# A change to a kernel

A Trainium2 kernel in Tile. Each change is traced through the code before it is run; then its result is given, and at the end why.

## The inputs

From the reference program:

~~~python
D_MODEL = 1024
BATCH = 1
SEQ = 1024
DEPTH = 2
N_MIXERS = 2
HEAD_DIM_A = 64
DIL_GROUPS = ((128, 1), (512, 4), (2048, 16))
HEADS_PER_GROUP_A = 6
N_HEADS_A = HEADS_PER_GROUP_A * len(DIL_GROUPS)
WIDTH_A = N_HEADS_A * HEAD_DIM_A
N_BUCKETS = 32
T5_MAX_DISTANCE = 1024
N_HEADS_B = 16
QK_NOPE_DIM = 64
QK_ROPE_DIM = 32
V_HEAD_DIM = 64
Q_LORA_RANK = 256
KV_LORA_RANK = 128
WIDTH_B = N_HEADS_B * V_HEAD_DIM
IN_B = Q_LORA_RANK + KV_LORA_RANK + QK_ROPE_DIM + WIDTH_B
ROPE_THETA = 10000.0
Q_BLOCK = 128
DEPTH_A = (DEPTH + N_MIXERS - 1) // N_MIXERS
DEPTH_B = DEPTH // N_MIXERS
DEEPNORM_ALPHA = (2.0 * DEPTH) ** 0.25
DEEPNORM_BETA = (8.0 * DEPTH) ** -0.25
LN_EPS = 1e-5
RMS_EPS = 1e-6
NEG_INF = -1e30
DA_HEADS = 4
DA_QK_DIM = 64
DA_V_DIM = 2 * DA_QK_DIM
DA_ROT_DIM = DA_QK_DIM // 4
ROPE_THETA_2 = 500000.0
RET_HEADS = 4
RET_QK_DIM = 32
RET_V_DIM = 2 * RET_QK_DIM
RET_THETA = 10000.0
RET_CHUNK = 128
POOL_GROUPS = 4
POOL_DIM = 64
IN_WIDTH = 2560
D_FF = 2816
def setup_inputs(seed=0):
    out = dict(first_inputs(seed))
    for name, value in second_inputs(seed + 1).items():
        if name != "x":
            out[name + "_2"] = value
    return out
def setup_inputs(seed=0):
    import zlib
    import numpy as np
    out = dict(_drawn_inputs(seed))
    spreads = {}
    factors = {'rel_bias': 8.0, 'ada_b': 8.0, 'b_q_norm': 8.0, 'b_w_uq': 7.866, 'b_kv_norm': 8.0}
    for name, (base, spread) in spreads.items():
        noise = np.random.default_rng([zlib.crc32(name.encode()), seed]).standard_normal(out[name].shape)
        drawn = base * np.exp(spread * noise) if base else spread * noise
        out[name] = __import__('jax').numpy.asarray(drawn.astype(out[name].dtype))
    for name, factor in factors.items():
        out[name] = (out[name] * factor).astype(out[name].dtype)
    return out
~~~

## The kernel

This version passes the check below. Parts that the changes do not touch are left out, as marked.

~~~python
import itertools
import math
from contextlib import ExitStack, contextmanager
import numpy as np
import concourse.bass as bass
import concourse.bacc as bacc
import concourse.tile as tile
from concourse import bass_utils, mybir
from concourse.masks import make_identity
F32 = mybir.dt.float32
F32R = mybir.dt.float32r
I32 = mybir.dt.int32
# ... lines 13 to 17 left out
P = 128
S = 1024
D = 1024
NT = 8
# ... lines 22 to 26 left out
HB = 16
# ... lines 28 to 30 left out
def host_constants():
# ... lines 32 to 50 left out
    pos = np.arange(S, dtype=f)
# ... lines 52 to 86 left out
class UT:
    def __init__(self, k, name):
        self.hi = [k.ut.tile([P, 4, KT, P], F32R, tag=f"uh{h}", name=f"uh{h}_{name}") for h in range(2)]
        self.lo = [k.ut.tile([P, 4, KT, P], F32R, tag=f"ul{h}", name=f"ul{h}_{name}") for h in range(2)]
# ... lines 91 to 94 left out
class Pools:
    def __init__(self, rest, tags):
        self.rest, self.tags = rest, tags
    def tile(self, shape, dtype, **kw):
        return self.tags.get(kw.get("tag"), self.rest).tile(shape, dtype, **kw)
class TagPool:
    def __init__(self, k, ctx, name, bufs, side):
        self.k, self.ctx, self.name, self.bufs, self.side, self.pools = k, ctx, name, bufs, side, {}
    def reserve(self, *tags):
        for t in tags:
            self.pools[t] = self.k.pool(self.ctx, f"{self.name}_{t}", bufs=self.bufs, side=self.side)
    def tile(self, shape, dtype, **kw):
        t = kw.get("tag") or kw["name"]
        if t not in self.pools:
            self.reserve(t)
        return self.pools[t].tile(shape, dtype, **kw)
PASSES = ((1, 0), (0, 0), (0, 1))
class Kern:
    def __init__(self, nc, tc, ins, out):
# ... lines 114 to 117 left out
        self.ps = Pools(None, {})
# ... lines 119 to 122 left out
    def tr(self, *args):
        ins = self.nc.tensor.transpose(*args)
        if self.pin:
            self.tc.keep_in_program_order(ins)
    def nm(self, s):
        self.n += 1
        return f"{s}_{self.n}"
    def pool(self, ctx, name, bufs=1, space=None, side="left"):
        kw = {} if space is None else {"space": space}
        if space != DRAM:
            kw["side"] = side
        return ctx.enter_context(self.tc.tile_pool(name=self.nm(name), bufs=bufs, **kw))
    def tags(self, ctx, name, bufs=1, side="left"):
        return TagPool(self, ctx, name, bufs, side)
    def psum(self, ctx, left="", right=""):
        for side, tags in (("left", left), ("right", right)):
            for t in tags:
                self.ps.tags[t] = self.pool(ctx, "ps" + t, space=PSUM, side=side)
    def pp(self, tag, bufs, shape=None):
        return self.ps.tile(shape or [P, 512], F32, tag=tag, bufs=bufs, name=self.nm(tag))
    def raw(self, shape=None):
        return self.wr.tile(shape or [P, 1024], F32, tag="wr", bufs=5, name=self.nm("wr"))
# ... lines 145 to 152 left out
    def wsplit(self, hi, lo, raw, eng=None, cut=1, act=False):
        (self.nc.scalar.copy if act else self.nc.vector.tensor_copy)(hi, raw)
        n = hi.shape[-1] // cut
        for c in range(cut):
            cs = slice(c * n, (c + 1) * n)
            (eng or self.nc.gpsimd).tensor_tensor(lo[..., cs], raw[..., cs], hi[..., cs].bitcast(F32), OP.subtract)
    def bcast_load(self, dst, row):
        self.nc.sync.dma_start(dst, row.partition_broadcast(P))
    def load_w(self, pool, w, c0, n, kts=KT, tag="w", bufs=None, dve=0, cut=1):
# ... lines 162 to 165 left out
        for k0 in range(0, kts, step):
            m = min(step, kts - k0)
            r = self.raw([P, step, n])
# ... lines 169 to 186 left out
    def gemm_T_half(self, w, ut, half, ps, cols=slice(0, P), kts=range(KT)):
# ... lines 188 to 191 left out
    def gemm_N(self, ps, w, cols, lhs, kts=KT):
# ... lines 193 to 198 left out
    def transposes(self, dst, src, n):
        for k in range(n):
            self.tr(dst[:, k], src[:, k * P:(k + 1) * P], self.ident)
# ... lines 202 to 207 left out
    def rsqrt(self, y, v, pool, src=None, mul=1.0, eps=0.0):
# ... lines 209 to 214 left out
        if v.shape[-1] == 1 and len(v.shape) == 2:
# ... lines 216 to 218 left out
            for _ in range(3):
# ... lines 220 to 223 left out
        for _ in range(3):
# ... lines 225 to 230 left out
    def rms_rstd(self, src, n, eps, junk, pool):
        nc = self.nc
        srcs = src if isinstance(src, list) else [src]
        sums = [pool.tile([P, 1], F32, tag="ss", bufs=4, name=self.nm("ss")) for _ in srcs]
# ... lines 235 to 243 left out
    def setup(self, ctx):
# ... lines 245 to 248 left out
        self.dr = self.pool(ctx, "dram", space=DRAM)
        self.ident = self.cp.tile([P, P], F32, name="ident")
        make_identity(nc, self.ident)
        self.xs = [self.dr.tile([S, D], F32, name=f"xs{j}") for j in range(2)]
        self.modd = self.dr.tile([4, 1024], F32, name="modd")
    def transposed_columns(self, dst, rows_ap, nrow, pool):
# ... lines 255 to 257 left out
        ps = self.pp("t", 2)
        self.tr(ps[:, :nrow], t, self.ident[:nrow, :nrow])
        nc.vector.tensor_copy(dst, ps[:, :nrow])
    def phase_A(self, x_in):
        nc, i = self.nc, self.i
        with ExitStack() as ctx:
# ... lines 264 to 266 left out
            tvd = self.dr.tile([18, 512], F32, name="tvd")
            tbd = self.dr.tile([18, P, 512], F32, name="tbd")
            self.psum(ctx, "tg")
            with ExitStack() as c0:
                tp = self.tags(c0, "a0", side="right")
# ... lines 272 to 296 left out
                for g in range(3):
                    ps = self.pp("x", 3)
                    self.mm(ps[:6, :], rb[:, g * 6:(g + 1) * 6], oh[:, g, :], start=True, stop=True)
                    tvs.append(tp.tile([6, 512], F32, tag="tv", bufs=3, name=self.nm("tv")))
# ... lines 301 to 312 left out
                for kt in range(KT):
                    for j in range(2):
                        r = self.raw()
# ... lines 316 to 319 left out
                        else:
                            nc.vector.scalar_tensor_tensor(acc[:, j], r, cs[:, kt:kt + 1], acc[:, j], OP.mult, OP.add)
                for c0 in (0, WA, 2 * WA):
                    self.ready[c0] = self.load_w(self.wp, i["a_w_in"][0], c0, P, dve=1 - c0)
                mp = self.pp("m", 1, [16, P])
                for c in range(16):
                    self.mm(mp, cz[:, c * 16:c * 16 + 16], acc[:, c // 8, c % 8 * P:(c % 8 + 1) * P],
                            start=(c == 0), stop=(c == 15))
                row = tp.tile([16, P], F32, name="row")
                nc.vector.tensor_copy(row, mp)
                mt = self.pp("t", 2)
                self.tr(mt[:, :16], row, self.ident[:16, :16])
                nc.vector.tensor_tensor(mc, mc, mt[:, :16], OP.add)
                for t in range(4, NT):
                    self.tc.keep_in_program_order(load_x(t))
                for h in range(2):
                    if h:
                        for t in range(4, NT):
                            turn_x(t)
                    for kt in range(KT):
                        xm = tp.tile([P, 512], F32, tag="xm", bufs=4, name=self.nm("xm"))
                        nc.vector.tensor_scalar(xm, xT[h][:, kt], mc[:, 8 + kt:9 + kt], mc[:, kt:kt + 1], OP.mult, OP.add)
                        nc.scalar.activation(ut.hi[h][:, :, kt], xT[h][:, kt], AF.Identity,
                                             bias=mc[:, kt:kt + 1], scale=mc[:, 8 + kt:9 + kt])
                        eng = nc.gpsimd if kt % 3 == 2 else nc.vector
                        eng.tensor_tensor(ut.lo[h][:, :, kt], xm.rearrange("p (t n) -> p t n", n=P),
                                          ut.hi[h][:, :, kt].bitcast(F32), OP.subtract)
                for g in range(3):
                    nc.sync.dma_start(tvd[g * 6:(g + 1) * 6, :], tvs[g])
                    nc.sync.dma_start(tbd[g * 6:(g + 1) * 6],
                                      tvd[g * 6:(g + 1) * 6, None, :].to_broadcast([6, P, 512]))
# ... lines 351 to 360 stand in the diff
            groups = [(hp, g) for hp in range(3) for g in range(3)]
            qkv, os = {}, {}
            fills = [self.dil_project(lp, ut, w_in, *grp, qkv) for grp in groups]
            sgs = {}
            gates = {grp: self.dil_gate(lp, ut, w_in, *grp, sgs) for grp in groups}
            gate_w = lambda hp, g: 3 * WA + g * 384 + hp * P
            self.w_in, self.order = w_in, []
            for hp, g in groups:
                if hp and g == 0:
                    self.order += [gate_w(hp - 1, gg) for gg in range(3)]
                self.order += [j * WA + g * 384 + hp * P for j in range(3)]
            self.order += [gate_w(2, g) for g in range(3)]
            for n, _ in enumerate(fills[0]):
                self.pin = n >= 5
            mods = self.mod_jobs(lp, cs, ((0, 2), (1, 0), (1, 1), (1, 2)))
            more, pend = [], []
            def fill(n):
                while n and more:
                    if next(more[0], self) is self:
                        more.pop(0)
                    else:
                        n -= 1
            def step(job, n):
                if job:
                    job.scores()
                if pend:
                    pend[0].transpose()
                fill(n)
                if pend:
                    pend.pop().values()
                if job:
                    pend.append(job)
            for j, (hp, g) in enumerate(groups):
# ... lines 394 to 402 stand in the diff
                done = 0
                for m, job in enumerate(jobs):
# ... lines 405 to 425 stand in the diff
        w = self.next_w(c0)
        self.next_w(c0, 1)
        ps = [self.pp("g", 2) for _ in range(2)]
        sg = sgs[hp, g] = lp.tile([P, S], F32, tag="sg", bufs=2, name=self.nm("sg"))
        for h in range(2):
            for k0 in (0, 4):
                self.gemm_T_half(w, ut, h, ps[h], kts=range(k0, k0 + 4))
                if k0:
                    th = lp.tile([P, 512], F32, tag="xs", bufs=3, name=self.nm("th"))
                    self.silu2(sg[:, h * 512:(h + 1) * 512], ps[h], th)
                yield
# ... lines 437 to 445 stand in the diff
        nc.sync.dma_start(yT[c0:c0 + P, :], sg)
        yield
    def mod_jobs(self, lp, cs, jobs):
        nc, i = self.nc, self.i
        accs, rows = {}, {}
        def load(slot, layer, part, kt):
            rows[slot, kt] = r = self.raw()
            nc.sync.dma_start(r, i["ada_w"][layer, kt * P:(kt + 1) * P, part * 1024:(part + 1) * 1024])
        def weigh(slot, kt):
            r = rows.pop((slot, kt))
            if kt == 0:
                accs[slot] = r
            acc = accs[slot]
            if kt == 0:
                w = nc.vector.tensor_scalar(acc, r, cs[:, 0:1], None, OP.mult)
            else:
                w = nc.vector.scalar_tensor_tensor(acc, r, cs[:, kt:kt + 1], acc, OP.mult, OP.add)
            self.tc.keep_in_program_order(w)
        def reduce(slot, layer, part):
            ab = self.raw([1, 1024])
            nc.sync.dma_start(ab, i["ada_b"][layer, None, part * 1024:(part + 1) * 1024])
            for q in range(2):
                qs = slice(q * 512, (q + 1) * 512)
                ps = self.pp("t", 2)
                self.mm(ps[:1], self.ones, accs[slot][:, qs], start=True, stop=True)
                if part == 1:
                    nc.vector.scalar_tensor_tensor(ab[:, qs], ps[:1], 1.0, ab[:, qs], OP.add, OP.add)
                else:
                    nc.vector.tensor_tensor(ab[:, qs], ps[:1], ab[:, qs], OP.add)
            nc.sync.dma_start(self.modd[slot, None, :], ab)
        def taps(l):
            rows[l] = self.raw([2 * NCT, 4, P])
            nc.sync.dma_start(rows[l][:, 0:3], i["conv_w_2"][l].rearrange("j (c p) -> c j p", p=P))
            nc.sync.dma_start(rows[l][:, 3], i["conv_b_2"][l].rearrange("(c p) -> c p", p=P))
        def turn(l):
            ps = self.pp("t", 2, [P, 4, P])
            for j in range(4):
                self.tr(ps[:, j, :2 * NCT], rows[l][:, j], self.ident[:2 * NCT, :2 * NCT])
            nc.vector.tensor_copy(self.cw[l], ps[:, :, :2 * NCT])
        self.cw = [self.cp.tile([P, 4, 2 * NCT], F32, name=f"cw{l}") for l in range(2)]
        for slot, job in enumerate(jobs):
            for kt in range(KT + 1):
# ... lines 488 to 491 left out
                yield
            for _ in range(3):
                yield
            reduce(slot, *job)
            yield
        for l in range(2):
            taps(l)
            yield
        for _ in range(3):
            yield
        for l in range(2):
            turn(l)
            yield
    def dil_project(self, lp, ut, w_in, hp, g, res):
        nc = self.nc
        dil = DILS[g]
        c0 = g * 384 + hp * P
# ... lines 509 to 512 left out
        hl = S // dil // 2
        halves = [slice(0, hl), slice(hl, 2 * hl)]
        out = res[hp * 3 + g] = []
        def project(c, h, evac, tag):
            w = self.next_w(c)
            self.next_w(c, 1)
            ps = self.pp(tag, 2)
            for k0 in (0, 4):
                self.gemm_T_half(w, ut, h, ps, kts=range(k0, k0 + 4))
                if k0:
                    evac(h, perm(ps))
                yield
        def tiles(*names):
            return [lp.tile([P, S], F32R, tag=n, bufs=2, name=self.nm(n)) for n in names]
        def split_q(q):
            def evac(h, ps):
                for r, o, t in zip(rows, rows[::-1], q):
                    nc.scalar.copy(flat(t[r])[:, :, halves[h]], ps[r])
                for r, o, t in zip(rows, rows[::-1], q):
                    nc.vector.tensor_tensor(flat(t[o])[:, :, halves[h]], ps[r],
                                            flat(t[r])[:, :, halves[h]].bitcast(F32), OP.subtract)
            return evac
        def split_k(k, low):
            def evac(h, ps):
                for r, t in zip(rows, k):
                    nc.scalar.copy(flat(t[r])[:, :, halves[h]], ps[r])
                for r, o, t, u in zip(rows, rows[::-1], k, low):
                    for d in (r, o):
                        nc.vector.tensor_tensor(flat(u[d])[:, :, halves[h]], ps[r],
                                                flat(t[r])[:, :, halves[h]].bitcast(F32), OP.subtract)
                for r, o, t in zip(rows, rows[::-1], k):
                    nc.scalar.copy(flat(t[o])[:, :, halves[h]], ps[r])
            return evac
        rows = [slice(a * 64, a * 64 + 64) for a in range(2)]
# ... lines 547 to 553 stand in the diff
        for j, h in order if first else sorted(order):
            yield from project(j * WA + c0, h, evacs[j], "t" if first and (j, h) == (2, 0) else "g")
        vh = lp.tile([P, NT, P], F32R, tag="vh", bufs=2, name=self.nm("vh"))
        vl = lp.tile([P, NT, P], F32R, tag="vl", bufs=2, name=self.nm("vl"))
        out.append((vh, vl))
        for h in range(2):
            tp = self.pp("t", 2, [P, 4, P])
            self.transposes(tp, vt[:, h * 512:(h + 1) * 512], 4)
            self.split(vh[:, h * 4:h * 4 + 4], vl[:, h * 4:h * 4 + 4], tp)
        yield
    def dil_batches(self, lp, hp, g, tbd, std, qkv, os):
        nc = self.nc
        dil = DILS[g]
        kern = self
        def perm(ap):
            return ap.rearrange("p (i d) -> p d i", d=dil)
        def flat(ap):
            return ap.rearrange("p (d i) -> p d i", d=dil)
        o = os[hp, g] = lp.tile([P, S], F32, tag="o", bufs=3, name=self.nm("o"))
        class Head:
            def __init__(self, a):
                self.a, self.r0 = a, a * 64
                T = lp.tile([P, 384], F32, tag="T", bufs=2, name=kern.nm("T"))
                src = tbd[g * 6 + hp * 2 + a]
                nc.sync.dma_start(T, bass.AP(src.tensor, src.offset + 127, [[511, P], [1, 384]]))
                if g == 2:
                    nc.vector.memset(T[0:64, 192:256], NEG)
                    nc.vector.memset(T[64:128, 128:192], NEG)
                bat = []
                if g == 0:
                    bat.append((64, 128, [(0, 0, 64), (960, 896, 0)], [T[0:64, 128:256], T[0:64, 64:192]]))
                    for j0 in (1, 3, 5, 7):
                        js = [j for j in (j0, j0 + 1) if j < 8]
                        bat.append((128, 256, [(128 * j - 64, 128 * j - 128, 128 * j) for j in js], [T[:, 64:320]]))
                elif g == 1:
                    for qt in range(2):
                        bs = T[:, 128:384] if qt == 0 else T[:, 0:256]
                        for ph in (0, 2):
                            bat.append((128, 256, [(p * 256 + qt * P, p * 256, p * 256 + qt * P)
                                                   for p in (ph, ph + 1)], [bs]))
                else:
                    for j0 in (0, 4):
                        bat.append((128, 128, [(j * P, j * P, j * P) for j in range(j0, j0 + 4)], [T[:, 128:256]]))
                self.stats = lp.tile([P, 9, 2], F32, tag="stats", bufs=2, name=kern.nm("stats"))
# ... lines 598 to 601 left out
                for n, b in enumerate(bat):
                    self.jobs.append(Job(self, col, n == len(bat) - 1, *b))
                    col += len(b[2])
            def finish(self):
# ... lines 606 to 613 left out
                dst = std[hp][:, c:c + 2]
# ... lines 615 to 625 left out
                        nc.sync.dma_start(v[e], st[e * 64:(e + 1) * 64, 0:8])
        class Job:
            def __init__(self, head, col, last, rows, wd, tl, bias):
                self.head, self.col, self.last, self.rows, self.wd, self.tl, self.bias = head, col, last, rows, wd, tl, bias
                self.nblk = wd // P
            def scores(self):
                rows, wd, tl, bias, col, hd = self.rows, self.wd, self.tl, self.bias, self.col, self.head
                q, k = qkv[:2]
                nb = len(tl)
                sp = kern.pp("s", 2, [P, 512 // wd, wd])
                for j, (q0, k0, _) in enumerate(tl):
                    qa = q[hd.a][:, q0:q0 + rows]
                    for n in range(2):
                        kern.mm(sp[:rows, j, :], qa, k[n][hd.a][:, k0:k0 + wd], start=(n == 0), stop=(n == 1))
                xs = self.xs = lp.tile([P, 512 // wd, wd], F32, tag="xs", bufs=3, name=kern.nm("xs"))
                if len(bias) == 1:
                    nc.vector.scalar_tensor_tensor(xs[:rows, :nb], sp[:rows, :nb], 0.125,
                                                   bias[0][:, None, :].to_broadcast([rows, nb, wd]),
                                                   OP.mult, OP.add)
                else:
                    for j in range(nb):
                        nc.vector.scalar_tensor_tensor(xs[:rows, j], sp[:rows, j], 0.125, bias[j],
                                                       OP.mult, OP.add)
                nc.vector.tensor_reduce(hd.nmx[:rows, col:col + nb], xs[:rows, :nb], AX.X, OP.max, negate=True)
                for j in range(nb):
                    nc.scalar.activation(xs[:rows, j], xs[:rows, j], AF.Exp, bias=hd.nmx[:rows, col + j:col + j + 1],
                                         accum_out=hd.sm[:rows, col + j:col + j + 1])
            def transpose(self):
                rows, nb, nblk = self.rows, len(self.tl), self.nblk
                tp = kern.pp("t", 2, [P, 4, P])
                for j in range(nb):
# ... lines 657 to 664 stand in the diff
                hd, rows, nblk = self.head, self.rows, self.nblk
                vh, vl = qkv[2]
                if hd.ops is None:
                    hd.ops = kern.pp("o", 1, [P, 1024])
                vs = slice(hd.r0, hd.r0 + 64)
                for j, (q0, k0, op) in enumerate(self.tl):
                    n = 0
                    for b in range(nblk):
                        kb = k0 // P + b
                        for x, y in ((vl, self.ph), (vh, self.ph), (vh, self.pl)):
                            kern.mm(hd.ops[:64, op:op + rows], x[:, kb, vs], y[:, j * nblk + b, :rows],
                                    start=(n == 0), stop=(n == 3 * nblk - 1))
                            n += 1
                if self.last:
                    hd.finish()
# ... lines 680 to 690 stand in the diff
        nc.scalar.activation(e, e, AF.Exp)
        for g in range(3):
            nc.vector.tensor_tensor(z[:, :, :, g], e[:, :, :, g], st[:, :, :, g, 1], OP.mult)
        nc.vector.tensor_reduce(zz, z, AX.X, OP.add)
# ... lines 695 to 703 stand in the diff
        eng.tensor_tensor(t[1], b, sin, OP.mult)
        eng.tensor_tensor(t[3], a, sin, OP.mult)
        eng.tensor_tensor(t[2], b, cos, OP.mult)
        eng.tensor_tensor(a, t[0], t[1], OP.subtract)
        eng.tensor_tensor(b, t[2], t[3], OP.add)
    def phase_B(self, ut):
        nc, i = self.nc, self.i
        w_in = i["b_w_in"][0]
        sgd = self.dr.tile([1024, S], F32, name="sgd")
        yT = self.dr.tile([1024, S], F32, name="yTb")
        rd = self.dr.tile([HB, S], F32, name="rdb")
        with ExitStack() as ctx:
            kp = self.tags(ctx, "bk")
            cr = ExitStack()
            rp = self.tags(cr, "bl", side="right")
            lat = [rp.tile([P, 3, S], F32R, name=self.nm("lat")) for _ in range(2)]
            kbuf = [[kp.tile([96, S], F32R, name=self.nm("kb")) for _ in range(2)] for _ in range(4)]
            rope = kp.tile([P, NT, 2, 16], F32, name="rope32")
            nc.sync.dma_start(rope, i["k_rope32"])
            with ExitStack() as c1:
                gp = self.tags(c1, "b1g", bufs=2)
                c0 = ExitStack()
                lp = self.tags(c0, "b1", side="right")
                self.psum(c1, "tnm", "g")
                gq = lp.tile([P, 384], F32, name="gq")
                self.bcast_load(gq[:, :256], i["b_q_norm"][0])
                self.bcast_load(gq[:, 256:], i["b_kv_norm"][0])
                w = self.load_w(lp, w_in, 0, 416, tag="wb", bufs=4, dve=1)
                cs = {}
                def latent(t):
# ... lines 734 to 749 left out
                def turn(t):
                    c = cs.pop(t)
                    tp = self.pp("t", 2, [P, 4, P])
                    self.transposes(tp, c, 3)
                    self.tr(tp[:32, 3, :], c[:, 384:416], self.ident)
                    ts = slice(t * P, (t + 1) * P)
                    self.split(lat[0][:, :, ts], lat[1][:, :, ts], tp[:, :3])
                    self.split(kbuf[0][0][64:96, ts], kbuf[0][1][64:96, ts], tp[:32, 3])
                for t in range(NT + 2):
                    if t < NT:
                        latent(t)
                    if t > 1:
                        self.pin = t < NT
                        turn(t - 2)
                self.pin = False
                c0.close()
                for j in range(8):
                    ps = [self.pp("g", 3) for _ in range(2)]
                    self.gemm_T(self.load_w(gp, w_in, 416 + j * P, P), ut, ps)
                    sg = gp.tile([P, S], F32, tag="sg", bufs=1, name=self.nm("sg"))
                    for h in range(2):
                        th = gp.tile([P, 512], F32, tag="th", bufs=2, name=self.nm("th"))
                        self.silu2(sg[:, h * 512:(h + 1) * 512], ps[h], th)
                    nc.sync.dma_start(sgd[j * P:(j + 1) * P, :], sg)
# ... lines 774 to 776 left out
            yb = yT.rearrange("(k p) n -> k p n", p=P)
# ... lines 778 to 782 left out
            with ExitStack() as c2:
                tail = self.mla_heads(c2, cr, lat, kbuf, rope, sgd, yT, rd, begin_tail)
        return self.tail_finish(ct, tail, parts[1:], i["b_w_out"][0], self.xs[0], 1)
    def mla_heads(self, ctx, cr, lat, kbuf, rope, sgd, yT, rd, begin_tail):
        nc, i = self.nc, self.i
        lp = self.tags(ctx, "b2")
        qp_ = self.tags(cr, "b2q", side="right")
# ... lines 790 to 793 left out
        def quad_w(qd):
            wq = self.load_w(qp_, w_uq, qd * 384, 384, 2, tag="wq", dve=qd == 0)
            qr = qp_.tile([P, NT, 4, 96], F32, tag="qr", bufs=1, name=self.nm("qr"))
            r = self.raw([P, 4, 2, 64])
# ... lines 798 to 801 left out
            vt = self.ut.tile([P, NT, 4, P], F32R, tag=("uh1", "ul1")[qd % 2], name=self.nm("v"))
            quad[qd] = (qr, wv, vt, wq)
        def quad_q(qd, t, ps):
            qr, _, _, wq = quad[qd]
# ... lines 806 to 810 left out
        def quad_v(qd, t, ps):
            _, wv, vt, _ = quad[qd]
# ... lines 813 to 815 left out
            self.split(vt[:, t, :, 0:64], vt[:, t, :, 64:128], ps)
        def pair_k(qd, pr, half, ps=None):
# ... lines 818 to 825 left out
        def pair_o(j):
            sg = lp.tile([P, S], F32, tag="sgb", bufs=1, name=self.nm("sg"))
            nc.sync.dma_start(sg, sgd[j * P:(j + 1) * P, :])
            pair[j] = (sg, lp.tile([P, S], F32, tag="ob", bufs=2, name=self.nm("o")))
        def head_qT(head, h, ps=None):
# ... lines 831 to 834 left out
            for t in range(4):
                self.tr(ps[:96, t, :], quad[head // 4][0][:, h * 4 + t, head % 4, :], self.ident)
            self.split(qh[:, h * 4:h * 4 + 4], ql[:, h * 4:h * 4 + 4], ps[:96], scale)
        stats, probs, outs, vps = {}, {}, {}, {}
        def scores(n):
# ... lines 840 to 851 left out
            pe = lp.tile([P, S], F32, tag="pe", bufs=2, name=self.nm("pe"))
# ... lines 853 to 865 left out
        def values(qp, part):
            head = qp // 4
            hq, a = head % 4, head % 2
            pt, vt, o = outs[qp], quad[head // 4][2], pair[head // 2][1]
# ... lines 870 to 872 left out
            for k in range(part * 4, part * 4 + 4):
                if k == 0:
                    self.mm(ps, vt[:, k, hq, :], pt[:, 0, k, :], start=True, stop=False)
                self.mm(ps[:64], vt[:, k, hq, 0:64], pt[:, 1, k, :], start=False, stop=False)
                if k:
                    self.mm(ps, vt[:, k, hq, :], pt[:, 0, k, :], start=False, stop=(k == KT - 1))
# ... lines 879 to 884 left out
        def finish(head):
# ... lines 886 to 889 left out
            if head % 2:
                j = head // 2
                sg, o = pair.pop(j)
                rb = self.raw()
                for b in range(2):
                    nc.sync.dma_start(rb[b * 64:(b + 1) * 64, :], rd[j * 2 + b].partition_broadcast(64))
                nc.gpsimd.tensor_tensor(sg, sg, rb, OP.mult)
                nc.gpsimd.tensor_tensor(o, o, sg, OP.mult)
                nc.sync.dma_start(yT[j * P:(j + 1) * P, :], o)
# ... lines 899 to 908 left out
        for n in range(NQ + 4):
# ... lines 910 to 916 left out
            more = head + 2 < HB and qd * 4 + 4 < HB
            if more and s == 0:
                quad_w(qd + 1)
            if more and 1 <= s < 9:
# ... lines 921 to 931 left out
            if more and 0 <= s < 8:
                quad_q(qd + 1, s, self.pp("g", 1))
            if more and s in (9, 11):
                pair_k(qd + 1, 0, s // 11)
            if more and s in (10, 12):
# ... lines 937 to 941 left out
    def tail_weights(self, pool, w_out, kts, gate, eng, pin=False):
        nc = self.nc
        w = {}
        for n, kt in enumerate(kts):
            r = self.raw()
# ... lines 947 to 950 left out
            w[kt] = [pool.tile([P, D], F32R, tag="wo", bufs=2 * len(kts), name=self.nm("wo")) for _ in range(2)]
            self.wsplit(w[kt][0], w[kt][1], r, nc.vector if n % 2 and eng is nc.vector else None, act=(pin and n % 2 == 0))
        return w
    def tail_begin(self, ctx, parts, w_out, layer, eng):
        pool = self.tags(ctx, "fe", side="right")
        if layer == 0:
            self.psum(ctx, "", "y")
        gate = self.raw()
        self.bcast_load(gate, self.modd[0] if layer == 0 else self.modd[3])
        w = self.tail_weights(pool, w_out, [k for ks, _ in parts for k in ks], gate, eng, layer == 0)
        return pool, gate, w, parts
    def tail_finish(self, ctx, early, late, w_out, x_res, layer):
        nc, i = self.nc, self.i
        ut = UT(self, f"n{layer}")
        xd = self.xs[layer]
        ep, gate, w, first = early
        with ctx:
            lp = self.tags(ctx, "ft")
            self.psum(ctx, "t", "y" if layer else "")
            w.update(self.tail_weights(lp, w_out, [k for ks, _ in late for k in ks], gate, nc.vector))
# ... lines 971 to 986 left out
            def product(t, side):
                pool, parts = sides[side]
                m = sum(len(ks) for ks, _ in parts)
                if side == 0:
                    ps[t] = self.pp("y", 2, [P, 1024])
                yr = pool.tile([P, m, P], F32, tag="yr", bufs=1, name=self.nm("yr"))
                yh = pool.tile([P, m, P], F32R, tag="yh", bufs=2 - side, name=self.nm("yh"))
                yl = pool.tile([P, m, P], F32R, tag="yl", bufs=2 - side, name=self.nm("yl"))
                c = 0
                for j, (ks, rows) in enumerate(parts):
                    m = slice(c, c + len(ks))
                    nc.sync.dma_start(yr[:, m], rows[:, :, t * P:(t + 1) * P].rearrange("k p n -> p k n"))
                    nc.scalar.copy(yh[:, m], yr[:, m])
                    eng = nc.gpsimd if side == 0 and layer else nc.vector
                    eng.tensor_tensor(yl[:, m], yr[:, m], yh[:, m].bitcast(F32), OP.subtract)
                    for kt in ks:
                        for n, (a, b) in enumerate(PASSES):
                            for h in range(2):
                                hs = slice(h * 512, (h + 1) * 512)
                                self.mm(ps[t][:, hs], (yh, yl)[b][:, c], w[kt][a][:, hs],
                                        start=(side == 0 and n == 0 and c == 0),
                                        stop=(side == 1 and n == 2 and j == len(parts) - 1 and kt == ks[-1]))
                        c += 1
            def norm(t):
                xt = self.raw()
# ... lines 1012 to 1056 left out
    def phase_mix(self, l, ut, x_res):
        nc, i = self.nc, self.i
        w_in = i["w_in_2"][l]
        mixd = self.dr.tile([S, 1024], F32, name=f"mixd{l}")
        with ExitStack() as ctx:
# ... lines 1062 to 1066 left out
            c1 = ExitStack()
            self.psum(c1, "", "xsv")
            rest = self.retention(self.tags(c1, "rt"), dp, wn, l, ut, w_in, mixd)
            def late_pool():
                c1.close()
# ... lines 1072 to 1077 left out
            def load_y(early, h):
                y0 = early[1][h] = self.raw([P, 2, 512])
# ... lines 1080 to 1086 left out
            def products(early, t):
                w, _, yy, ps = early
                ps.append(self.pp("y", 2, [P, 1024]))
# ... lines 1090 to 1101 left out
    def pool_mixer(self, lp, us, pooled, sums, l, mixd):
# ... lines 1103 to 1112 left out
        for ti in range(2):
# ... lines 1114 to 1116 left out
            for j, w_ in enumerate((1, 2) if ti == 0 else (1, 2, 4, 8)):
                r0 = 64 if w_ == (2, 8)[ti] else 0
                nx = sums[:, ti, j % 2]
                nc.vector.tensor_tensor(nx[r0:, w_:], cur[r0:, w_:], cur[r0:, :S - w_], OP.add)
                nc.vector.tensor_copy(nx[r0:, :w_], cur[r0:, :w_])
                lev.append(nx)
# ... lines 1123 to 1138 left out
    def retention(self, lp, dp, wn, l, ut, w_in, mixd):
        nc, i = self.nc, self.i
        us, pooled = dp.tile([P, 2, 2, S], F32, tag="dv0", name=self.nm("pu")).rearrange("p a b n -> a p b n")
        sums = dp.tile([P, 2, 2, S], F32, tag="dv1", name=self.nm("pc"))
# ... lines 1143 to 1145 left out
        sg = lp.tile([P, NT, 256], F32, name="rsg")
        cx = ExitStack()
        w_pool = [self.load_w(pool, w_in, 2304 + ti * P, P, dve=1)
                  for ti, pool in enumerate((wn, self.tags(cx, "wx", side="right")))]
# ... lines 1150 to 1182 left out
        for t in range(NT):
            th = lp.tile([P, 256], F32, tag="rth", bufs=2, name=self.nm("rth"))
            self.silu2(sg[:, t], proj(w, t), th)
# ... lines 1186 to 1194 left out
        km = [lp.tile([P, 4, P], F32, name=self.nm("rkm")) for _ in range(2)]
# ... lines 1196 to 1199 left out
        for t in range(NT):
# ... lines 1201 to 1203 left out
            self.tr(tp[:, 0], qk[:, t, 0:128], self.ident)
            self.tr(tp[:, 1], xq[:, 0:128], self.ident)
            self.tr(tp[:, 2], qk[:, t, 128:], self.ident)
# ... lines 1207 to 1242 left out
        def finish(t):
# ... lines 1244 to 1248 left out
            nc.gpsimd.tensor_tensor(v[:, t], v[:, t], sg[:, t], OP.mult)
            nc.sync.dma_start(mixd[t * P:(t + 1) * P, 512:768], v[:, t])
        return finish
    def diff_attention(self, dp, wn, l, ut, w_in, mixd, rest, late_pool, begin_tail, end, products):
# ... lines 1253 to 1257 left out
        cf, lv = self.raw([P, 3, P])[:, 0], self.raw([P, 2, 2, 64])
# ... lines 1259 to 1261 left out
        nc.vector.tensor_copy(cm[:, 1], self.ident)
# ... lines 1263 to 1273 left out
        for pr in range(2):
# ... lines 1275 to 1284 left out
            vs.append(v)
        lp = late_pool()
        wq, raw_qk, qs, ks, ex, pt, oas = {}, {}, {}, {}, {}, {}, {}
        def load_qk(h):
            wq[h] = []
            for k0 in (0, 4):
                r = self.raw([P, 4, 256])
# ... lines 1292 to 1310 left out
        def turn(n):
            h, t = divmod(n, NT)
            c = raw_qk.pop(n)
            if t % 4 == 0:
                ks[h, t // 4] = [lp.tile([P, 2, 512], F32R, tag=x, bufs=3, name=self.nm(x)) for x in ("dk", "dkl")]
            kk, kl = ks[h, t // 4]
            q = qs[n] = lp.tile([P, 2, P], F32R, tag="dq", bufs=4, name=self.nm("dq"))
            tp = self.pp("t", 2, [P, 4, P])
            self.transposes(tp, c.rearrange("p a b -> p (a b)"), 3)
            ts = slice(t % 4 * P, (t % 4 + 1) * P)
            nc.scalar.copy(kk[:, :, ts], tp[:, 1:3])
            rows = [slice(m * 64, (m + 1) * 64) for m in range(2)]
            for m, r in enumerate(rows):
                nc.scalar.copy(q[r, m], tp[r, 0])
            nc.vector.tensor_tensor(kl[:, :, ts], tp[:, 1:3], kk[:, :, ts].bitcast(F32), OP.subtract)
            for m, r in enumerate(rows):
                nc.vector.tensor_tensor(q[rows[1 - m], m], tp[r, 0], q[r, m].bitcast(F32), OP.subtract)
        def scores(n, m):
            h, t = divmod(n, NT)
            W = (t + 1) * P
# ... lines 1331 to 1336 left out
            for c0 in range(0, W, 512):
                c1 = min(W, c0 + 512)
                cs = slice(c0, c1)
                kk, kl = ks[h, c0 // 512]
                self.mm(sp[:, cs], q[:, m], kk[:, m, :c1 - c0], start=True, stop=False)
                self.mm(sp[:, cs], q[:, m], kl[:, m, :c1 - c0], start=False, stop=(c1 < W))
# ... lines 1343 to 1345 left out
            es.append(lp.tile([P, S], F32, tag=f"de{m}", bufs=3 - 2 * m, name=self.nm("de")))
# ... lines 1347 to 1395 left out
        for n in range(-LEAD, NQ + LAG + 1):
# ... lines 1397 to 1417 left out
            if 0 <= u - 1 < NQ:
                turn(u - 1)
# ... lines 1420 to 1440 left out
    def out_product(self, ps, y, w, kts, start=False, stop=False):
        m = 3 * len(kts) - 1
        for n, (kt, (a, b)) in enumerate(itertools.product(kts, PASSES)):
# ... lines 1444 to 1446 left out
    def mix_tail(self, ctx, early, l, mixd, x_res):
        nc, i = self.nc, self.i
        ut = UT(self, f"m{l}")
        w_early, _, yy, ps = early
        xd = self.dr.tile([S, D], F32, name=f"xm{l}")
        with ctx:
# ... lines 1453 to 1455 left out
            def weights(kt):
                w[kt] = hi, lo = [lp.tile([P, D], F32R, tag=f"wo{kt}{a}", name=self.nm("wo")) for a in range(2)]
                raw = self.raw() if kt in (1, 3) else lp.tile([P, D], F32, tag="wm", bufs=2, name=self.nm("wm"))
                nc.sync.dma_start(raw, i["w_out_2"][l, kt * P:(kt + 1) * P])
                self.wsplit(hi, lo, raw, nc.vector if kt in (1, 3) else None)
# ... lines 1461 to 1477 left out
            for t in range(NT):
# ... lines 1479 to 1481 left out
                else:
                    ps.append(self.pp("y", 2, [P, 1024]))
# ... lines 1484 to 1497 left out
                xt = self.raw()
# ... lines 1499 to 1502 left out
                us.append(self.pre_norm(xt, gb[:, 1], lp))
# ... lines 1504 to 1510 left out
        ps = self.pp("y", 2, [P, 1024])
        self.gemm_T_half(w, ut, 0, ps[:, :512])
        self.ready[c] = w, ps
    def phase_mlp(self, l, ut, x_res, last):
# ... lines 1515 to 1517 left out
        xd = None if last else self.dr.tile([S, D], F32, name=f"xf{l}")
        with ExitStack() as ctx:
            dw = self.tags(ctx, "dw", bufs=2, side="right")
# ... lines 1521 to 1524 left out
            slots = itertools.cycle((("y", 2), ("y", 2), ("g", 1)))
# ... lines 1526 to 1529 left out
            cuts = lambda t: halves if last and t == NT - 1 else (slice(0, D),)
            def load(t):
                if t < NT:
                    xts[t] = self.raw()
# ... lines 1534 to 1537 left out
            def residual(t):
# ... lines 1539 to 1541 left out
                for c in cuts(t):
                    self.tc.keep_in_program_order(
                        nc.vector.scalar_tensor_tensor(xt[:, c], y[:, t, c], rs[t], xt[:, c], OP.mult, OP.add))
                    dst = self.out if last else xd
# ... lines 1546 to 1552 left out
            def up(c, act):
# ... lines 1554 to 1561 left out
                t = lp.tile([P, S], F32, tag="z", bufs=4, name=self.nm("cv"))
                nc.scalar.activation(t, ps, AF.Identity, bias=cw[:, 3, c:c + 1], scale=cw[:, 2, c:c + 1])
                nc.vector.scalar_tensor_tensor(t[:, 1:], ps[:, :S - 1], cw[:, 1, c:c + 1], t[:, 1:],
                                               OP.mult, OP.add)
                nc.vector.scalar_tensor_tensor(t[:, 2:], ps[:, :S - 2], cw[:, 0, c:c + 1], t[:, 2:],
# ... lines 1567 to 1570 left out
            def gated(gate, val):
                nc.vector.tensor_tensor(gate, gate, val, OP.mult)
                hh = lp.tile([P, S], F32R, tag="hh", bufs=4, name=self.nm("hh"))
                hl = lp.tile([P, S], F32R, tag="hl", bufs=4, name=self.nm("hl"))
# ... lines 1575 to 1577 left out
            def down_psum(split=False):
                a, b = ([self.pp(*next(slots), [P, 1024]) for _ in range(2)] if split else
# ... lines 1580 to 1588 left out
            def weights(g0, n):
                return [self.load_w(dw if j < 2 else self.pw, w_dn[(g0 + j) * P:(g0 + j + 1) * P], 0, D, 1)[0]
# ... lines 1591 to 1604 left out
            for ct in range(NCT):
# ... lines 1606 to 1609 left out
                hs.append(gated(gate, up(NCT + ct, False)))
# ... lines 1611 to 1615 left out
            if not last:
# ... lines 1617 to 1621 left out
            ps = [down_psum() for _ in range(PRE)] + [None] * (NT - PRE)
            for t in range(PRE):
                down_tile(ps[t][0], hs, ws, t, 0, LAST - 1)
            for t in range(NT + LAGT):
                if t < NT:
                    self.pin = True
                    if t >= PRE:
                        ps[t] = down_psum(last and t == NT - 1)
                    half, full = ps[t]
                    down_tile(half, hs, ws, t, LAST - 1 if t < PRE else 0)
                    for c, p in zip(cuts(t), half if len(cuts(t)) > 1 else [full]):
                        nc.vector.tensor_tensor(y[:, t, c], y[:, t, c], p, OP.add)
                    if t:
                        residual(t - 1)
                    rstd(t)
                    if t == NT - 1:
                        residual(t)
                if not last and 1 < t <= NT + 1:
                    norm(t - 2)
                self.pin = False
                if not last and t >= LAGT:
                    self.to_T(y[:, t - LAGT], nut, t - LAGT)
                load(t + 5)
        return None if last else (nut, xd)
def build(nc, tc, ins, out):
    with ExitStack() as ctx:
        k = Kern(nc, tc, ins, out)
        k.setup(ctx)
        ut, xd = k.phase_A(ins["x"][0])
        ut, xd = k.phase_B(ut)
        k.pw = k.tags(ctx, "pw", bufs=3, side="right")
        for l in range(2):
            ut, xd = k.phase_mix(l, ut, xd)
            r = k.phase_mlp(l, ut, xd, l == 1)
            if r:
                ut, xd = r
def launch_arrays(inputs):
    a = {n: np.ascontiguousarray(np.asarray(v)) for n, v in inputs.items()}
    a.update(host_constants())
# ... lines 1661 to 1667 stand in the diff
        build(nc, tc, aps, out[0])
    res = bass_utils.run_bass_kernel_spmd(nc, [arrays], core_ids=[0])
    return np.asarray(res.results[0]["out"]).reshape(1, S, D)
~~~

## The check

Each version is built for the chip and then run in the instruction-level simulator with its race detector on. The run must end, and the outputs must be finite and agree with the reference within bounds. A version can fail by a data race, a semaphore race, a deadlock, NaN or inf, wrong values, a read of memory that it has not written, or a refusal by the build. The simulator fills memory that was never written with NaN and refuses most reads of bytes that still belong to an earlier tile. Tile gives a tile its slot at its first write; tiles of one tag take their slots in the order in which the code first writes them, while other ready work may be reordered; a deadlock over slots is found when the kernel is built.

## Change 1, to the kernel above

~~~diff
--- before.py
+++ after.py
@@ -351,10 +351,10 @@
             c1 = ExitStack()
             self.psum(c1, "", "so")
             ag = self.tags(ctx, "ag")
-            lp = Pools(self.tags(c1, "al", side="right"), {t: ag for t in ("sg", "wb", "xs", "o")})
+            lp = Pools(self.tags(c1, "al", side="right"), {t: ag for t in ("sg", "wb", "xs", "o", "dw", "dz")})
             yT = self.dr.tile([WA, S], F32, name="yTa")
             std = self.dr.tile([3, S, 12], F32, name="std")
-            wtd = self.dr.tile([3, 3, 2, S], F32, name="wtd")
+            wtd = self.dr.tile([3, 3, 2, NT, P], F32, name="wtd")
             parts = [([3 * g + hp for g in range(3)], yT.rearrange("(g h p) n -> h g p n", g=3, p=P)[hp])
                      for hp in range(3)]
             w_in = i["a_w_in"][0]
@@ -394,9 +394,12 @@
                 jobs = self.dil_batches(lp, hp, g, tbd, std, qkv[j], os)
                 pieces = 12
                 if hp and g == 0:
+                    turn_w = []
                     for gg in range(3):
                         more += [gates[hp - 1, gg], self.dil_product(lp, hp - 1, gg, sgs, os, wtd, yT)]
                         pieces += 5
+                    more.insert(1, itertools.chain.from_iterable(turn_w))
+                    pieces += 1
                 more += [fills[j + 1]] if j < 8 else [gates[2, 0]]
                 if j == 8:
                     pieces = 4
@@ -405,21 +408,21 @@
                     n = pieces * (m + 1) // len(jobs) - done
                     step(job, n)
                     if m == 0 and hp and g == 0:
-                        self.dil_weights(lp, hp - 1, std, wtd)
+                        turn_w.append(self.dil_weights(lp, hp - 1, std, wtd))
                     done += n
                     next(mods, None)
                 if j < 8:
                     fill(100)
             step(None, 0)
-            self.dil_weights(lp, 2, std, wtd)
+            turn_w = self.dil_weights(lp, 2, std, wtd)
             self.next_w(3 * WA + 2 * 384 + 2 * P)
             self.pin = False
             c1.close()
             ct = ExitStack()
             tail = self.tail_begin(ct, parts[:2], i["a_w_out"][0], 0, nc.vector)
-            for g in range(3):
-                for _ in itertools.chain(gates[2, g], self.dil_product(lp, 2, g, sgs, os, wtd, yT)):
-                    pass
+            last = [self.dil_product(lp, 2, g, sgs, os, wtd, yT) for g in range(3)]
+            for _ in itertools.chain(gates[2, 0], gates[2, 1], turn_w, *last[:2], gates[2, 2], last[2]):
+                pass
         return self.tail_finish(ct, tail, parts[2:], i["a_w_out"][0], x_in, 0)
     def dil_gate(self, lp, ut, w_in, hp, g, sgs):
         c0 = 3 * WA + g * 384 + hp * P
@@ -437,9 +440,9 @@
     def dil_product(self, lp, hp, g, sgs, os, wtd, yT):
         nc = self.nc
         sg = sgs[hp, g]
-        wb = self.raw()
+        wb = lp.tile([P, S], F32, tag="wb", bufs=1, name=self.nm("wb"))
         for a in range(2):
-            nc.sync.dma_start(wb[a * 64:(a + 1) * 64, :], wtd[hp, g, a, :].partition_broadcast(64))
+            nc.sync.dma_start(wb[a * 64:(a + 1) * 64, :], wtd[hp, g, a].rearrange("t p -> (t p)").partition_broadcast(64))
         nc.vector.tensor_tensor(sg, sg, wb, OP.mult)
         (nc.vector if hp == 2 else nc.gpsimd).tensor_tensor(sg, sg, os[hp, g], OP.mult)
         c0 = g * 384 + hp * P
@@ -547,7 +550,7 @@
         q, k, low = tiles("q0", "q1"), tiles("k0", "k1"), tiles("kl0", "kl1")
         out += [q, (k, low)]
         evacs = [split_q(q), split_k(k, low)]
-        vt = self.raw()
+        vt = lp.tile([P, S], F32, tag="vt", bufs=1, name=self.nm("vt"))
         evacs.append(lambda h, ps: nc.scalar.copy(flat(vt)[:, :, halves[h]], ps))
         first = hp + g == 0
         order = [(j, h) for h in range(2) for j in range(3)]
@@ -657,8 +660,8 @@
                     for b in range(nblk):
                         kern.tr(tp[:, j * nblk + b, :rows], self.xs[:rows, j, b * P:(b + 1) * P],
                                 kern.ident[:rows, :rows])
-                self.ph = lp.tile([P, 4, P], F32R, tag="pth", bufs=1, name=kern.nm("pth"))
-                self.pl = lp.tile([P, 4, P], F32R, tag="ptl", bufs=1, name=kern.nm("ptl"))
+                self.ph = lp.tile([P, 4, P], F32R, tag="pth", bufs=2, name=kern.nm("pth"))
+                self.pl = lp.tile([P, 4, P], F32R, tag="ptl", bufs=2, name=kern.nm("ptl"))
                 m = nb * nblk
                 kern.split(self.ph[:, :m, :rows], self.pl[:, :m, :rows], tp[:, :m, :rows])
             def values(self):
@@ -680,11 +683,12 @@
         return [job for a in range(2) for job in Head(a).jobs]
     def dil_weights(self, lp, hp, std, wtd):
         nc = self.nc
-        wb = self.raw()
+        wb = lp.tile([P, 224], F32, tag="dw", bufs=1, name=self.nm("dw"))
         st = wb[:, 0:96].rearrange("p (t a g s) -> p t a g s", t=NT, a=2, g=3)
         nc.sync.dma_start(st, std[hp].rearrange("(t p) (a g s) -> p t a g s", p=P, a=2, g=3))
         mn, zz = (wb[:, c:c + 16].rearrange("p (t a) -> p t a", a=2) for c in (96, 112))
-        e, z = (wb[:, c:c + 48].rearrange("p (t a g) -> p t a g", a=2, g=3) for c in (128, 176))
+        e = wb[:, 128:176].rearrange("p (t a g) -> p t a g", a=2, g=3)
+        z = wb[:, 176:224].rearrange("p (g a t) -> p t a g", a=2, g=3)
         nc.vector.tensor_reduce(mn, st[:, :, :, :, 0], AX.X, OP.min)
         for g in range(3):
             nc.vector.tensor_tensor(e[:, :, :, g], mn, st[:, :, :, g, 0], OP.subtract)
@@ -695,9 +699,14 @@
         nc.vector.reciprocal(zz, zz)
         for g in range(3):
             nc.vector.tensor_tensor(z[:, :, :, g], e[:, :, :, g], zz, OP.mult)
-        for g in range(3):
-            for a in range(2):
-                nc.sync.dma_start(wtd[hp, g, a, :].rearrange("(t p) -> p t", p=P), z[:, :, a, g])
+        def turn():
+            ps = self.pp("t", 2)
+            self.tr(ps[:48, :P], wb[:, 176:224], self.ident)
+            rows = lp.tile([48, P], F32, tag="dz", bufs=1, name=self.nm("dz"))
+            nc.vector.tensor_copy(rows, ps[:48, :P])
+            nc.sync.dma_start(wtd[hp].rearrange("g a t p -> (g a t) p"), rows)
+            yield
+        return turn()
     def rope_pairs(self, eng, a, b, cos, sin, pool, shp):
         t = [pool.tile(shp, F32, tag=f"rp{j}", bufs=2, name=self.nm("rp")) for j in range(4)]
         eng.tensor_tensor(t[0], a, cos, OP.mult)
@@ -1661,7 +1670,7 @@
     return a
 def kernel(**inputs):
     arrays = launch_arrays(inputs)
-    nc = bacc.Bacc("TRN2", target_bir_lowering=False, num_devices=1)
+    nc = bacc.Bacc("TRN2", target_bir_lowering=False, num_devices=1, dynamic_dma_scratch_size=1024)
     aps = {n: nc.dram_tensor(n, list(a.shape), F32, kind="ExternalInput").ap() for n, a in arrays.items()}
     out = nc.dram_tensor("out", [1, S, D], F32, kind="ExternalOutput").ap()
     with tile.TileContext(nc) as tc:
~~~

### Trace

**1. The diff, hunk by hunk.**
- `lp = Pools(...)`: tags `dw` and `dz` now map to `ag`. DRAM `wtd` goes from `[3,3,2,S]` to `[3,3,2,NT,P]`.
- Group loop: a list `turn_w`, a chained iterator at index 1 of `more`, one more piece.
- `dil_weights` results are kept. The final drain is reordered around `turn_w`.
- `dil_product`: `wb` moves from the raw pool to tag `wb`, 1 buffer. The `wtd` read is reshaped.
- `dil_project`: `vt` moves from raw to tag `vt`, 1 buffer.
- `pth`, `ptl`: 1 to 2 buffers.
- `dil_weights`: a 224-column tile `dw`; `z` laid out (g a t); a TensorE transpose through PSUM tag `t`, tile `dz`, one DMA.
- `Bacc` gets `dynamic_dma_scratch_size=1024`.

**2. Does the empty chain die before it is filled?**
`itertools.chain.from_iterable(turn_w)` holds an iterator over an empty list. If `fill` reaches it before the append, it is popped and the turn never runs, leaving `wtd` unwritten. For `g == 0`, `bat` has 1 + 4 = 5 entries per head, so 10 jobs. `pieces` = 12 + 15 + 1 = 28. At m=0, n = 28*1//10 = 2. `more` is empty on entry, because `fill(100)` drained the last group: at most 12 gate, 3 product, 1 turn and 13 project yields, plus none left over. The list is therefore [gate0, chain, prod0, gate1, prod1, gate2, prod2, fill]. `dil_gate` yields four times (two h, two k0). The two pieces at m=0 stay in gate0. The append follows `step`. At m=1, n = 5 - 2 = 3: two gate yields, gate0 popped, then the turn. The list iterator sees the appended generator. Closed by `n = pieces * (m + 1) // len(jobs) - done` being 2 against 4 gate yields. The same numbers hold for hp=2.

**3. Are the std statistics complete when `dil_weights` runs?**
The last job of (hp-1, g=2) sits in `pend`. At m=0 `pend.pop().values()` runs inside `step` and calls `hd.finish()`, before `dil_weights`. For hp=2, `step(None, 0)` does it. The body of `finish` is partly left out, but its position is unchanged.

**4. Is `dil_weights` still executed at the call?**
The `yield` is inside nested `turn`, so the outer body stays ordinary: loads and VectorE work are emitted at once, and `turn()` returns a generator. It closes over `lp`, `wb`, `wtd`, `hp`, all parameters or locals of that call.

**5. Column layout of `dw`.**
`st` 0:96 (8*2*3*2), `mn` 96:112, `zz` 112:128, `e` 128:176, `z` 176:224. The end, 224, equals the tile width. `z[p,t,a,g]` lies at 176 + g*16 + a*8 + t. `z[:, :, :, g]` is still (t, a), matching `e` and `zz`, and the reduce over the last dim still sums g. Every one of the 48 columns is written on 128 partitions.

**6. The transpose.**
`self.tr(ps[:48, :P], wb[:, 176:224], self.ident)` takes [128,48] with a 128x128 identity and writes [48,128], 512 bytes in one bank. TensorE may read SBUF and write PSUM; the VectorE copy of `ps[:48, :P]` goes PSUM to SBUF in fp32; the DMA reads SBUF. All are legal by the Trainium skill's PSUM page. An fp32 transpose sets accumulate bits, but does a later group in that bank suffer? The page says a first matmul with `first_mm` clears the bank's bits in its quadrants; the visible groups in tag `t` start with `start=True`, and others there are transposes.
Row r = g*16 + a*8 + t. `wtd[hp].rearrange("g a t p -> (g a t) p")` has the same row order. The reader's `"t p -> (t p)"` gives position t*128 + p, and `std` was read with `(t p)`. The values land where the old per-column DMAs placed them.

**7. Is `wtd` written before it is read?**
In `more`, the chain precedes prod0, so the DMA to `wtd[hp-1]` is traced before the broadcasts. In the final drain `turn_w` precedes `*last[:2]`. The dependency then runs through the tracked DRAM tile. The Trainium skill's DMA page says that issuing on one queue does not order two DMAs and that the completion semaphore is needed; Tile generates that wait from the read-after-write on `wtd`.

**8. Final drain and the `sg` slots.**
`sg` has 2 buffers. At j=8, `g == 2` gives 4 jobs and `pieces = 4`, one piece each, so gate(2,0) has made its four yields. The chain ends it, then runs gate(2,1): both slots are full. Would gate(2,2) need a third with sg0 still unread? No: products 0 and 1 come before it in the chain. `last` holds unstarted generators, so `sg = sgs[hp, g]` is evaluated only after its gate. Weight order remains gate 0, 1, 2, as `self.order` lists.

**9. Pools after `c1.close()`.**
The turn for hp=2 uses `dz` and the products use `wb`, after `al` closed. Both tags map to `ag`, entered on `ctx`. They were first opened on the left side at hp=1, while the `c1` pools here sit on the right. `dw` for hp=2 is also in `ag`, so its late read is of a live tile. PSUM `t` belongs to `ctx`. The closing line is the map with `"dw", "dz"`.

**10. Single-buffer tags and cycles.**
- `dw`: hp=0's tile is read by its turn at j=3, m=1; the next is written at j=6.
- `dz`: freed by its DMA before the next turn.
- `wb`: each product finishes its VectorE multiply before the next product's load in code order.
- `vt`: both halves are written, then transposed, before the next project generator begins.
- `t`: the turn takes a slot after the pending job's `tp`; the VectorE copy releases it and needs nothing later on TensorE.

The pinned transpose waits on the std DMA and VectorE work, which depend only on earlier TensorE instructions.

Could `o` (3 buffers) close a cycle, with prod0 now later? prod0 is the sixth piece. Cumulative pieces are 2, 5, 8, so it is traced at m=2. The new group's first `finish` comes when job 4 is popped at m=5. The old reader precedes the new writer. The raw pool loses users and gains none.

**11. Space.**
Growth per partition in phase A: `wb` 4096, `vt` 4096, `pth`/`ptl` 2*2048 = 4096, `dw` 896, `dz` 512, in all 13696 bytes. The Trainium skill's SBUF page puts the DMA-descriptor scratch at 16 KiB per partition; cutting it to 1024 frees 15360. Net use falls by 1664 bytes, provided the parameter sizes that reserve. After `c1.close()` only 5504 bytes of growth remain.

Does the small scratch starve a DMA? The rings serve software descriptors from GpSimd. Every printed DMA is issued by `nc.sync`, which is HWDGE and has no SBUF ring. Lines left out could differ, and nothing printed suggests one.

**12. Extra `pth`/`ptl` buffers.**
`split` and `values` touch the same regions as before. One more slot only relaxes the wait.

**13. Weighing.**
No fault was followed to a failure. The riskiest new access is the broadcast read of `wtd`, which depends on the lazily filled chain. It closes on n = 2 at m=0 against four gate yields. What remains uncertain is the scratch size together with unseen lines. The forecast is that the version passes.

Verdict before the run: it passes the check (chance of passing: 88 in 100).

### Result

The version passed the check. It also gave the right result on a Trainium2 chip.

## Why change 1 passed

A near version was refused by the build:

~~~text
AssertionError: assertion failed: !self.released
  line 424, in phase_A: for _ in itertools.chain(gates[2, 0], gates[2, 1], turn_w, *last[:2], gates[2, 2], last[2]):
  line 705, in turn: rows = lp.tile([48, P], F32, tag="dz", bufs=1, name=self.nm("dz"))
  line 99, in tile: return self.tags.get(kw.get("tag"), self.rest).tile(shape, dtype, **kw)
  line 110, in tile: return self.pools[t].tile(shape, dtype, **kw)
~~~

From that version to this one:

~~~diff
--- before.py
+++ after.py
@@ -352,5 +352,5 @@
             self.psum(c1, "", "so")
             ag = self.tags(ctx, "ag")
-            lp = Pools(self.tags(c1, "al", side="right"), {t: ag for t in ("sg", "wb", "xs", "o")})
+            lp = Pools(self.tags(c1, "al", side="right"), {t: ag for t in ("sg", "wb", "xs", "o", "dw", "dz")})
             yT = self.dr.tile([WA, S], F32, name="yTa")
             std = self.dr.tile([3, S, 12], F32, name="std")
~~~

The change splits `dil_weights`: the softmax work is traced at the call, while the transpose, the `dz` tile and the DMA to `wtd` wait in the generator `turn()`. For hp=2 that generator is drained after `c1.close()`. The tiles that it allocates must therefore come from a pool that outlives `c1`. `{t: ag for t in ("sg", "wb", "xs", "o", "dw", "dz")}` ensures this, because `ag` is entered on `ctx`.

The near version lacks only `"dw", "dz"` in that map. Both tags then fall to `self.rest`, the `al` pools entered on `c1`. The message shows the late call: the drain over `turn_w` reaches `rows = lp.tile([48, P], F32, tag="dz", ...)`, and the pool asserts `!self.released`. The rule, that a closed pool gives no tile, comes from the message. The `dw` read one line earlier, `self.tr(ps[:48, :P], wb[:, 176:224], self.ident)`, would also have used a tile of a closed pool, in space that `tail_begin` could hand out; the message does not name it, and its outcome is not run.

The other delicate place is the list still empty when `itertools.chain.from_iterable(turn_w)` is built. It holds because `fill` takes 28*1//10 = 2 pieces at m=0, against four yields of `dil_gate`, so the append comes before the chain is reached.

The trace in hindsight. Step 9 reached what the near version breaks: the hp=2 turn runs after `c1.close()`, and the map with `"dw", "dz"` keeps both tiles in `ag`. Step 13 ranked the lazily filled chain first instead; step 2 closes that correctly, with 2 pieces at m=0, 3 at m=1, and the turn as the fifth piece.

The sums of step 11 recount: 13696 bytes of growth, 15360 freed, 1664 net. They rest on a guess about what `dynamic_dma_scratch_size=1024` reserves, and on left-out lines for the absence of GpSimd DMAs. The result settles that the kernel builds and gives the right values with that setting, in the simulator and on the chip; it does not confirm the byte figures. Step 3 leaned on a partly left-out `finish`.

To carry over. When part of a helper is deferred into a generator, find where its last instance is drained and check that every tag it allocates maps to a pool still open there. If it is queued through a list filled later, count the pieces consumed before the append.
